# A change to a kernel

A Trainium2 kernel in raw Bass. Each change is traced through the code before it is run; then its result is given, and at the end why.

## The inputs

From the reference program:

~~~python
D_MODEL = 1024
BATCH = 1
SEQ = 256
DEPTH = 2
POOL_WINDOWS = (2, 4, 8, 16)
N_POOL_GROUPS = len(POOL_WINDOWS)
POOL_WIDTH = D_MODEL // 2
POOL_GROUP = POOL_WIDTH // N_POOL_GROUPS
POOL_OUT_GROUP = D_MODEL // N_POOL_GROUPS
ATTN_HEADS = 8
HEAD_DIM = 64
ATTN_WIDTH = ATTN_HEADS * HEAD_DIM
MOBA_BLOCK = 256
MOBA_TOPK = 3
Q_CHUNK = 16
N_BRANCHES = 2
IN_WIDTH = POOL_WIDTH + 3 * ATTN_WIDTH + N_BRANCHES * D_MODEL
PEER_HEADS = 8
PEER_NKEYS = 128
PEER_EXPERTS = PEER_NKEYS * PEER_NKEYS
PEER_QDIM = 256
PEER_HALF = PEER_QDIM // 2
PEER_TOPK = 16
TOKEN_CHUNK = 128
EPS = 1e-6
kernel_name = "hybrid_pool_moba_peer_trunk"
_drawn_inputs = setup_inputs
def setup_inputs(seed: int = 0) -> dict:
    key = jax.random.key(seed)
    ks = jax.random.split(key, 14)
    f = jnp.float32
    nrm = lambda k_, shape, s: jax.random.normal(k_, shape, f) * s
    return {
        "x": nrm(ks[0], (BATCH, SEQ, D_MODEL), 1.0),
        "mix_norm": 1.0 + nrm(ks[1], (DEPTH, D_MODEL), 0.02),
        "w_in": nrm(ks[2], (DEPTH, D_MODEL, IN_WIDTH), D_MODEL ** -0.5),
        "w_pool": nrm(ks[3], (DEPTH, N_POOL_GROUPS, POOL_GROUP, POOL_OUT_GROUP), POOL_GROUP ** -0.5),
        "pool_scale": 1.0 + nrm(ks[4], (DEPTH, D_MODEL), 0.02),
        "w_attn_up": nrm(ks[5], (DEPTH, ATTN_WIDTH, D_MODEL), ATTN_WIDTH ** -0.5),
        "w_out": nrm(ks[6], (DEPTH, D_MODEL, D_MODEL), D_MODEL ** -0.5),
        "ffn_norm": 1.0 + nrm(ks[7], (DEPTH, D_MODEL), 0.02),
        "peer_wq": nrm(ks[8], (DEPTH, D_MODEL, PEER_HEADS * PEER_QDIM), D_MODEL ** -0.5),
        "peer_keys": nrm(ks[9], (DEPTH, 2, PEER_NKEYS, PEER_HALF), PEER_HALF ** -0.5),
        "peer_u": nrm(ks[10], (DEPTH, PEER_EXPERTS, D_MODEL), D_MODEL ** -0.5),
        "peer_v": nrm(ks[11], (DEPTH, PEER_EXPERTS, D_MODEL), PEER_HEADS ** -0.5),
        "final_norm": 1.0 + nrm(ks[12], (D_MODEL,), 0.02),
    }
def setup_inputs(seed=0):
    import zlib
    import numpy as np
    out = dict(_drawn_inputs(seed))
    spreads = {}
    factors = {}
    for name, (base, spread) in spreads.items():
        noise = np.random.default_rng([zlib.crc32(name.encode()), seed]).standard_normal(out[name].shape)
        drawn = base * np.exp(spread * noise) if base else spread * noise
        out[name] = __import__('jax').numpy.asarray(drawn.astype(out[name].dtype))
    for name, factor in factors.items():
        out[name] = (out[name] * factor).astype(out[name].dtype)
    return out
~~~

## The kernel

This version passes the check below. Parts that the changes do not touch are left out, as marked.

~~~python
from contextlib import ExitStack
from math import ceil
import numpy as np
import concourse.bass as bass
from concourse import mybir
F32 = mybir.dt.float32
U32 = mybir.dt.uint32
ALU = mybir.AluOpType
ACT = mybir.ActivationFunctionType
AX = mybir.AxisListType
P = 128
S = 256
NT = S // P
D = 1024
KC = D // P
HEADS, DH = 8, 64
WINDOWS = (2, 4, 8, 16)
NG = len(WINDOWS)
GOUT = D // NG
AW = HEADS * DH
NA = AW // P
PH, NK, TOPK = 8, 128, 16
NHP = 2 * PH
HK = PH * TOPK
EXPERTS = NK * NK
EPS = 1e-6
# ... lines 27 to 37 stand in the diff
C_Q, C_K, C_V, C_P, C_GATE = 0, 2, 4, 6, 8
C_UP = C_GATE + 8
C_OUT = C_UP + 2
# ... lines 41 to 47 stand in the diff
NEXT_CHUNKS = (C_K, C_K + 1, C_V, C_V + 1)
HEAD_PAIRS = [(hd, hd + 2) for hd in range(HEADS) if hd % 4 < 2]
HEAD_ORDER = [hd for heads in HEAD_PAIRS for hd in heads]
# ... lines 51 to 56 left out
OUTS = 4
# ... lines 58 to 63 left out
C_END = C_SHORT + NG * REACH
# ... lines 65 to 68 left out
def constants(gains):
# ... lines 70 to 73 left out
    q, k = np.arange(P)[:, None] + (NT - 1) * P, np.arange(S)[None, :]
# ... lines 75 to 78 left out
def weight_chunks(w_in, w_attn_up, w_out, peer_wq):
# ... lines 80 to 83 left out
    w_in = np.concatenate([w_in[:, :, AW:4 * AW], w_in[:, :, :AW], w_in[:, :, 4 * AW:]], axis=2)
# ... lines 85 to 93 left out
def build(nc, consts, chunks, uv, x, side, rows, w_pool, pool_scale, out):
    depth = side.shape[0]
    windows = depth * NT
    with ExitStack() as ctx:
        def sb(name, shape, dt=F32):
            return ctx.enter_context(nc.sbuf_tensor(name, shape, dt))
        def sem(name):
            return ctx.enter_context(nc.semaphore(name))
        cst = sb("cst", [P, C_END])
# ... lines 103 to 109 stand in the diff
        keysT = beside[:, 0:KEYS].rearrange("p (a n) -> p a n", a=2)
        first_gainT = cst[:, C_GAIN:C_DIST].rearrange("p (n k) -> p n k", n=2)
        later_gainT = beside[:, KEYS:].rearrange("p (n k) -> p n k", n=2)
# ... lines 113 to 126 stand in the diff
        ssum = sb("ssum", [P, HEADS])
        srec = sb("srec", [P, HEADS])
        sv = sb("sv", [P, 2, TOPK])
# ... lines 130 to 136 left out
        cmax = sb("cmax", [P, 1])
        gsum = sb("gsum", [P, 1])
        prob = sb("prob", [P, HK])
# ... lines 140 to 145 stand in the diff
        later_kT = soft[:, HEAD_PAIRS[-1][0]:HEAD_PAIRS[-1][1] + 1:2, :]
        tmp = junk = buf2[:, 0:D]
        rinv_all = buf2[:, 0:P]
        merged = buf2[:, D:2 * D]
        mergedT = merged.rearrange("p (k n) -> p k n", n=P)
        ring = sb("ring", [P, RING, 2 * D])
        next_hT_made = ring[:, 0, D:2 * D].rearrange("p (k n) -> p k n", n=P)
        next_hT = buf1[:, D:2 * D].rearrange("p (k n) -> p k n", n=P)
        dots = sb("dots", [P, COLS])
        half_p = sb("half_p", [P, COLS])
        sq = sb("sq", [P, 2])
        arg = sb("arg", [P, 2])
        th = sb("th", [P, 2])
# ... lines 159 to 171 stand in the diff
        tables_in = sem("tables_in")
        side_in = sem("side_in")
        gains_in = sem("gains_in")
        scale_in = sem("scale_in")
        wpool_in = sem("wpool_in")
        out_in = sem("out_in")
# ... lines 178 to 183 stand in the diff
        rinv_copied = sem("rinv_copied")
        wpool_scaled = sem("wpool_scaled")
        smax_done = sem("smax_done")
# ... lines 187 to 196 left out
        expert_ready = sem("expert_ready")
        dve_step = sem("dve_step")
        dot_done = sem("dot_done")
        act_step = sem("act_step")
# ... lines 201 to 210 left out
        def x_of(tile):
            return xs[:, tile * D:(tile + 1) * D]
        def normed(t):
            return buf2[:, t * D:(t + 1) * D]
        def blocks(b):
            return b[:, :].rearrange("p (k n) -> p k n", n=P)
        def when(w, tick):
            return TICKS * (w - 1) + MIX_START + tick
# ... lines 219 to 234 left out
        def head_tick(w, h, step):
            if w == 0:
                return first_heads[h][step]
            return when(w, (last_heads if w == windows - 1 else later_heads)[h] + 2 * step)
        shared = {ceil(chunk_tick(w, c)) for w in range(1, windows) for c in range(CHUNKS)
                  if w > 1 or c not in NEXT_CHUNKS}
# ... lines 241 to 248 left out
        def experts_of(w, h):
            return PH * w + h + 2
        def tensor_rows(t):
            return sum(len(rows_on_tensor(i)) for i in range(t))
        def vector_rows(t):
            return 2 * t - tensor_rows(t)
        def advance(running, tick):
            for mix in running:
                while mix[1] <= tick:
                    mix[1] = next(mix[0], NEVER)
        def streamed(mixes, stream_row):
            running = [[mix, -NEVER] for mix in mixes]
            advance(running, -1)
            for t in range(windows * TICKS):
                for r in range(2):
# ... lines 264 to 269 stand in the diff
        slot_turns = {use: n for n, use in enumerate(slot_order)}
        def early_place(w, c):
            if w == 0:
                return c % (RING - 1), c // (RING - 1)
            i = RING - 1 - len(NEXT_CHUNKS) + NEXT_CHUNKS.index(c)
            return i, len(range(i, EARLY, RING - 1))
        def norm_turn(m):
# ... lines 277 to 294 stand in the diff
                for j in range(4):
                    r = row + 4 * n + j
                    ins = pe.matmul(b[:, j * P:(j + 1) * P], ident[0:G_ROWS, r:r + 1].to_broadcast([G_ROWS, P]),
                                    gains[:, :], start=True, stop=True)
                ins.then_inc(bank_full, 1)
        def tensor_mix(pe, w):
            tile, layer = w % NT, w // NT
# ... lines 302 to 304 left out
            def filled(name, ins):
                ins.then_inc(bank_full, 1)
                return bank_full, job[w, name] + 1
            def turn(name, reader, lo, n, of=tile):
                b = claim(name, reader)
                for j in range(n):
                    ins = pe.transpose(b[:, j * P:(j + 1) * P], x_of(of)[:, (lo + j) * P:(lo + j + 1) * P], ident)
                filled(name, ins)
            def turn_mixed(n):
                lo, blocks_ = ((0, 4), (4, 2), (6, 2))[n]
                pe.wait_ge(x_mixed, OUTS * w + (lo + blocks_) // 2)
                turn(f"g{n}", a_done, lo, blocks_)
# ... lines 317 to 347 left out
            def cols_by(c, name, n, reader=a_done):
                yield due(c)
                b = claim(name, reader)
                for m in range(n):
                    if m:
                        through(c + m - 1, ins)
                        yield due(c + m)
                    wt = weights(c + m)
                    for half in range(2):
                        lo = half * P
                        for k in range(KC):
                            if c == C_Q and m == half == 0 and k % 4 == 0:
                                pe.wait_ge(*read(w, f"h{k // 4}"))
                            ins = pe.matmul(b[:, m * CW + lo:m * CW + lo + P], wt[k][:, lo:lo + P], hT[:, k, :],
                                            start=(k == 0), stop=(k == KC - 1))
                freed[w, c + n - 1] = filled(name, ins)
            def next_keys_values():
# ... lines 365 to 374 left out
                ins.then_inc(bank_full, 1)
# ... lines 376 to 384 left out
                ins.then_inc(bank_full, 1)
                freed[1, C_V + 1] = bank_full, job[1, "v"] + 1
            def first_query():
                wt = weights(C_PQ)
                sides = [claim(f"pq0{'ab'[r]}", a_done) for r in range(2)]
                for n, ks in enumerate((range(4), range(4, 6), range(6, KC))):
                    if n:
                        pe.wait_ge(*read(w, f"g{n}"))
# ... lines 393 to 398 left out
                for r in range(2):
                    pe.wait_ge(*read(w, f"pq0{'ab'[r]}"))
# ... lines 401 to 405 left out
            if w < NT:
                pe.wait_ge(x_in[w], 16)
            else:
                pe.wait_ge(x_final, 2 * (w - NT + 1))
            turn("h0", v_done, 0, 4)
            turn("h1", v_done, 4, 4)
            def spread_rinv(name, m):
                pe.wait_ge(root_done, norm_turn(m) + 1)
                b = claim(name, rinv_copied)
                filled(name, pe.matmul(b[:, 0:P], stat[:, 0, 2:3].to_broadcast([P, P]), ident, start=True, stop=True))
# ... lines 416 to 420 left out
            yield from cols_by(C_Q, "q", 2)
            if w == 0:
                spread_rinv("next_rinv", 2)
            if w != 1:
                yield from cols_by(C_K, "k", 2)
                yield from rows_by(C_V, "v", a_done)
            yield when(w, 11.5 if w == 1 else 11)
            pe.wait_ge(*read(w, "q" if w == 1 else "k"))
            for n, heads in enumerate(HEAD_PAIRS):
                b = claim(f"qk{n}", v_done)
                for m, hd in enumerate(heads):
                    o, c = (hd % 2) * DH, hd // 2
                    for s in range(sources):
                        its = later_kT[o:o + DH, c // 2, (c % 2) * P:(c % 2 + 1) * P] if s else kT[o:o + DH, c, :]
                        ins = pe.matmul(b[:, m * S + s * P:m * S + (s + 1) * P], qT[o:o + DH, c, :], its,
# ... lines 436 to 447 stand in the diff
                b = claim(f"soft{hd // 2}", a_done)
                for m in range(2):
                    for s in range(sources):
                        ins = pe.transpose(b[:, m * S + s * P:m * S + (s + 1) * P],
                                           soft[:, hd + m, s * P:(s + 1) * P], ident)
                filled(f"soft{hd // 2}", ins)
            yield when(w, 20)
            pe.wait_ge(*read(w, "p"))
            pe.wait_ge(wpool_scaled, layer + 1)
            for n in range(2):
                b = claim(f"pool{n}", v_done)
                for j in range(4):
                    g, lo = 2 * n + j // 2, (j % 2) * P
# ... lines 461 to 467 stand in the diff
            for hd in range(HEADS):
# ... lines 469 to 478 stand in the diff
                    pe.wait_ge(*read(w, "o"))
                wt, b = weights(C_UP + n, UPW), claim(f"up{n}", v_done)
# ... lines 481 to 484 left out
                freed[w, C_UP + n] = filled(f"up{n}", ins)
            for n in range(OUTS):
                if w == 0 and n == OUTS - 1:
                    turn_mixed(0)
                yield due(C_OUT + n)
                wt, b = weights(C_OUT + n), claim(f"out{n}", x_mixed)
# ... lines 491 to 494 left out
                freed[w, C_OUT + n] = filled(f"out{n}", ins)
# ... lines 496 to 503 left out
            pe.wait_ge(*read(w, "g0"))
# ... lines 505 to 508 left out
            else:
                pe.wait_ge(*read(w, "g2"))
            for h in range(0 if w else 1, PH):
# ... lines 512 to 516 left out
                pe.wait_ge(*read(w, f"pq{h}"))
                b = claim(f"score{h}", a_done)
# ... lines 519 to 528 left out
        def tensor_row(pe, t, r):
# ... lines 530 to 533 left out
            if last and n == TICKS // 2 and r == 0:
                pe.wait_ge(x_mixed, OUTS * windows)
                pe.wait_ge(dve_summed, vector_rows(t))
                for m in range(2):
                    pe.matmul(ybank[m][:, :], ident, x_of(w % NT)[:, m * BANK:(m + 1) * BANK], start=False, stop=False)
# ... lines 539 to 542 left out
            for m in range(2):
                ins = pe.matmul(ybank[m][:, :], diag[:, nth % DIAGS, :],
                                ring[:, (2 * t + r) % RING, D + m * BANK:D + (m + 1) * BANK],
                                start=(nth == tensor_rows(w * TICKS)),
                                stop=(nth == tensor_rows((w + 1) * TICKS) - 1))
            ins.then_inc(pe_summed, 1)
# ... lines 549 to 556 stand in the diff
                return lambda b: b[:, 0:n * P].rearrange("p (k n) -> p k n", n=P)
            def squares(n):
                act.activation(junk, x_of(tile), ACT.Square, accum_out=stat[:, n, 0:1]).then_inc(ssq_done, 1)
            def root(n):
                act.wait_ge(rinv_done, norm_turn(2 * w + n) + 1)
                act.activation(stat[:, n, 2:3], stat[:, n, 1:2], ACT.Sqrt).then_inc(root_done, 1)
                act.wait_ge(root_done, norm_turn(2 * w + n) + 1)
            def next_norm():
                act.wait_ge(x_in[1], 16)
                act.activation(gates[:, 0:D], x_of(1), ACT.Square, accum_out=stat[:, 0, 0:1]).then_inc(ssq_done, 1)
                act.wait_ge(bank_full, job[0, "rinv"] + 1)
                act.wait_ge(rinv_done, norm_turn(2) + 1)
                act.activation(stat[:, 0, 2:3], stat[:, 0, 1:2], ACT.Sqrt).then_inc(root_done, 1)
            def turned(n):
                b = filled_bank(act, w, f"g{n}")
                for j, k in enumerate((range(4), range(4, 6), range(6, 8))[n]):
                    ins = act.activation(hT[:, k, :], b[:, j * P:(j + 1) * P], ACT.Copy, scale=gain_of(layer)[:, 1, k:k + 1])
# ... lines 574 to 581 stand in the diff
                    act.activation(soft[:, hd, 0:width], soft[:, hd, 0:width], ACT.Exp, bias=smax[:, hd:hd + 1],
                                   accum_out=ssum[:, hd:hd + 1]).then_inc(exp_done, 1)
            def normalise(lo):
                act.wait_ge(srec_done, w + 1)
                for hd in range(lo, lo + 2):
                    act.activation(soft[:, hd, 0:width], soft[:, hd, 0:width], ACT.Copy,
                                   scale=srec[:, hd:hd + 1]).then_inc(soft_done, 1)
            def soft_out(n):
                copy_out(f"soft{n}", softT[:, 2 * n:2 * n + 2, 0:width],
# ... lines 591 to 593 left out
            def keys(w):
                if w % NT == 0:
                    act.activation(kT[:, :, :], blocks(filled_bank(act, w, "k")), ACT.Copy).then_inc(a_done, 1)
                else:
# ... lines 598 to 604 stand in the diff
                if w == 0:
                    act.wait_ge(x_in[0], 16)
                else:
                    act.wait_ge(x_final, 2 * (w - NT + 1))
# ... lines 609 to 614 left out
            copy_out("q", qT[:, :, :], scale=DH ** -0.5)
# ... lines 616 to 625 left out
            if tile:
                act.wait_ge(carry_made, layer + 1)
                act.activation(reached[:, :, 0:REACH], carried, ACT.Copy)
            else:
                act.activation(carried, blocks(filled_bank(act, w, "p"))[:, :, P - REACH:], ACT.Copy
                               ).then_inc(carry_made, 1)
            act.activation(reached[:, :, REACH:], blocks(filled_bank(act, w, "p")), ACT.Copy).then_inc(p_copied, 1)
# ... lines 633 to 638 left out
            gate(0)
# ... lines 640 to 646 left out
            gate(1)
            yield when(w, 20.5)
            soft_out(0)
            yield when(w, 21)
            soft_out(1)
            yield when(w, 21.5)
# ... lines 653 to 663 stand in the diff
                act.activation(warm[:, 1:2], gelu_bias[:, :], ACT.Sqrt)
            yield when(w, 38)
            if w == 0:
                act.wait_ge(ident_in, 16)
                act.wait_ge(merged_done, 2)
                act.wait_ge(*read(w, "next1"))
                act.activation(next_hT, next_hT_made, ACT.Copy).then_inc(next_moved, 1)
# ... lines 671 to 678 left out
            if w:
                act.wait_ge(x_mixed, OUTS * (w + 1))
# ... lines 681 to 683 left out
                else:
                    act.wait_ge(*read(w - 1, "gain1"))
                squares(1)
            yield when(w, 43)
            if w == 0:
                copy_out("pq0a", pqT[:, 0:1, :], first(1))
                copy_out("pq0b", pqT[:, 1:2, :], first(1))
                root(1)
                copy_out("score0a", score[:, 0:1, :], first(1), scale=stat[:, 1, 2:3])
                copy_out("score0b", score[:, 1:2, :], first(1), scale=stat[:, 1, 2:3])
            else:
                root(1)
            for h in range(0 if w else 1, PH):
                yield score_tick(w, h) - (0 if w else 0.5)
                copy_out(f"pq{h}", pqT[:, 2 * h:2 * h + 2, :], first(2))
                yield score_tick(w, h) + (1 if w else 0.5)
                copy_out(f"score{h}", score[:, 2 * h:2 * h + 2, :], first(2), scale=stat[:, 1, 2:3])
                if w == 0 and h == 1:
                    top(act, 0, 0)
# ... lines 703 to 708 stand in the diff
                           accum_out=gsum[:, 0:1]).then_inc(top_exp, 1)
        def scalar_tops(act, w):
# ... lines 711 to 720 stand in the diff
            if n % (TOPK // 2) == r == 0:
                act.wait_ge(prob_ready, PH * w + n // (TOPK // 2) + 1)
            act.wait_ge(dot_done, 2 * t + r + 1)
            act_stepped(act.activation(sq[:, r:r + 1], dots[:, c:c + 1], ACT.Square))
            act.activation(half_p[:, c:c + 1], dots[:, c:c + 1], ACT.Copy, scale=prob[:, 2 * n + r:2 * n + r + 1])
            act.wait_ge(act_step, act_steps[0])
            act_stepped(act.activation(arg[:, r:r + 1], sq[:, r:r + 1], ACT.Identity, scale=0.044715 * GELU_C,
                                       bias=gelu_bias[:, 0:1]))
            act.wait_ge(act_step, act_steps[0])
            act_stepped(act.activation(th[:, r:r + 1], arg[:, r:r + 1], ACT.Tanh, scale=dots[:, c:c + 1]))
            act.wait_ge(act_step, act_steps[0])
            ins = act.activation(wgt[:, c:c + 1], th[:, r:r + 1], ACT.Identity, scale=half_p[:, c:c + 1],
# ... lines 733 to 736 left out
            act_stepped(ins)
            nth = tensor_rows(t) + rows_on_tensor(t).index(r)
            act.wait_ge(act_step, act_steps[0])
            if nth >= DIAGS:
                act.wait_ge(pe_summed, nth - DIAGS + 1)
            act.activation(diag[:, nth % DIAGS, :], ident, ACT.Copy, scale=wgt[:, c:c + 1]).then_inc(diag_done, 1)
        steps = [0]
        def step(ins):
            ins.then_inc(dve_step, 1)
            steps[0] += 1
        def settle(dve):
            dve.wait_ge(dve_step, steps[0])
# ... lines 749 to 754 left out
        def vector_mix(dve, w):
            tile, layer = w % NT, w // NT
            width = (tile + 1) * P
            def bank(name):
# ... lines 759 to 784 left out
            def maximum():
                dve.tensor_scalar(cmax[:, :], cv[:, 0:1], -1.0, None, ALU.mult).then_inc(cmax_done, 1)
# ... lines 787 to 796 left out
            def pick_side(a, lo, n, hot):
                best = hot.shape[2]
                these = slice(lo, lo + n)
# ... lines 800 to 807 left out
            def experts(h, lo, n):
                these = slice(lo, lo + n)
# ... lines 810 to 812 left out
                dve.tensor_scalar(expert[:, h * TOPK + lo:h * TOPK + lo + n], picked[:, 0, these],
                                  float(layer * EXPERTS), None, ALU.add).then_inc(expert_ready, 1)
            def one_hot(h):
                return score[:, 2 * h:2 * h + 2, :].rearrange("p a (k i) -> p (a k) i", i=TOPK)
            def first_experts():
                for r in range(2):
                    dve.wait_ge(*read(w, f"score0{'ab'[r]}"))
# ... lines 820 to 828 left out
            def weigh_heads(h):
                mine = prob[:, h * TOPK:(h + 1) * TOPK]
# ... lines 831 to 833 left out
                dve.tensor_scalar(mine, mine, gsum[:, 0:1], 0.5, ALU.mult, ALU.mult).then_inc(prob_ready, 1)
            def copy_rinv(name):
                dve.tensor_copy(rinv_all[:, :], bank(name)[:, 0:P]).then_inc(rinv_copied, 1)
                dve.wait_ge(*read(w, name))
            def norm_half(dst, name, half):
                b = bank(f"{name}{half}")
                for j in range(4):
                    k = 4 * half + j
                    ins = dve.scalar_tensor_tensor(out=dst[:, k, :], in0=b[:, j * P:(j + 1) * P],
# ... lines 843 to 857 left out
            if w == 0:
# ... lines 859 to 862 left out
                dve.wait_ge(*read(w, "next1"))
                dve.wait_ge(tables_in, 16)
            for n, heads in enumerate(HEAD_PAIRS):
                yield when(w, 13 + n / 2)
                b = bank(f"qk{n}")
                for m, hd in enumerate(heads):
                    slope = 2.0 ** (-8.0 * (hd + 1) / HEADS)
                    ins = dve.scalar_tensor_tensor(
# ... lines 871 to 873 left out
                dve.wait_ge(*read(w, f"qk{n}"))
# ... lines 875 to 890 left out
            if tile == 0:
                for g, wide in enumerate(WINDOWS):
                    lo = REACH - wide + 1
                    step(dve.tensor_tensor(reached[:, g, lo:lo + REACH], reached[:, g, lo:lo + REACH],
                                           cst[:, C_SHORT + g * REACH:C_SHORT + (g + 1) * REACH], ALU.mult))
                settle(dve)
            b = bank("p")
            for g, wide in enumerate(WINDOWS):
                lo = REACH - wide + 1
                ins = dve.scalar_tensor_tensor(out=mT[:, g, :], in0=reached[:, g, lo:lo + P], scalar=1.0 / wide,
                                               in1=b[:, g * P:(g + 1) * P], op0=ALU.mult, op1=ALU.subtract)
            ins.then_inc(v_done, 1)
            if tile == 0:
                yield when(w, 18)
                dve.wait_ge(wpool_in, 16 * (layer + 1))
                if layer == 0:
                    dve.wait_ge(scale_in, 16)
                    dve.tensor_tensor(wpool[:, :, :], wpool[:, :, :],
                                      ring[:, 0, 0:D].rearrange("p (g o) -> p g o", o=GOUT),
                                      ALU.mult).then_inc(wpool_scaled, 1)
                else:
                    for n in range(2):
                        dve.tensor_tensor(wpool[:, 2 * n:2 * n + 2, :], wpool[:, 2 * n:2 * n + 2, :],
                                          bank(f"scale{n}")[:, :].rearrange("p (g o) -> p g o", o=GOUT),
                                          ALU.mult).then_inc(v_done, 1)
                    dve.wait_ge(*read(w, "scale1"))
                    dve.sem_inc(wpool_scaled, 1)
            for n in range(2):
                yield when(w, 25 + n / 2)
                if n == 0:
# ... lines 921 to 927 stand in the diff
                yield when(w, 28 + n / 2)
# ... lines 929 to 935 stand in the diff
                dve.tensor_tensor(merged[:, cols], merged[:, cols], tmp[:, cols], ALU.add).then_inc(merged_done, 1)
            for n in range(OUTS):
                yield when(w, 33 + 1.5 * n)
                part = x_of(tile)[:, n * CW:(n + 1) * CW]
                dve.scalar_tensor_tensor(out=part, in0=bank(f"out{n}")[:, 0:CW], scalar=0.5, in1=part,
                                         op0=ALU.mult, op1=ALU.add).then_inc(x_mixed, 1)
            yield when(w, 42)
            if w == 0:
                dve.wait_ge(x_mixed, OUTS)
                dve.scalar_tensor_tensor(out=tmp, in0=x_of(tile), scalar=1.0, in1=x_of(tile), op0=ALU.mult,
                                         op1=ALU.mult, accum_out=stat[:, 1, 0:1]).then_inc(ssq_done, 1)
            inverse_mean(dve, 2 * w + 1)
            if w == 0:
# ... lines 949 to 956 left out
                for a in range(2):
                    pick_side(a, 8, 8, tmp[:, 0:P].rearrange("p (k i) -> p k i", i=TOPK))
                experts(0, 8, 8)
            for h in range(0 if w else 1, PH):
                yield head_tick(w, h, 0) - 0.5
                dve.wait_ge(*read(w, f"score{h}"))
# ... lines 963 to 975 left out
        def hand_over(dve, w):
            if w:
                dve.wait_ge(dot_done, HK * w)
            dve.wait_ge(root_done, norm_turn(2 * w + 1) + 1)
# ... lines 980 to 988 stand in the diff
                dve.scalar_tensor_tensor(out=tok[:, cols], in0=x_of(w % NT)[:, cols], scalar=stat[:, 1, 2:3],
                                         in1=filled_bank(dve, w, f"gain{n}")[:, :], op0=ALU.mult,
                                         op1=ALU.mult).then_inc(v_done, 1)
            dve.wait_ge(*read(w, "gain1"))
        def dot(dve, g):
            at = g % COLS
            dve.wait_ge(row_landed[g % RING], 16 * (g // RING + 1))
            dve.scalar_tensor_tensor(out=ring[:, g % RING, 0:D], in0=ring[:, g % RING, 0:D], scalar=1.0,
                                     in1=tok[:, :], op0=ALU.mult, op1=ALU.mult,
                                     accum_out=dots[:, at:at + 1]).then_inc(dot_done, 1)
        def weighted(dve, t, r):
# ... lines 1000 to 1003 left out
            else:
                dve.wait_ge(x_mixed, OUTS * (w + 1))
            total, c = x_of(w % NT), (2 * t + r) % COLS
            dve.scalar_tensor_tensor(out=total, in0=ring[:, (2 * t + r) % RING, D:2 * D], scalar=wgt[:, c:c + 1],
                                     in1=total, op0=ALU.mult, op1=ALU.add).then_inc(dve_summed, 1)
        def close(dve, w):
            dve.wait_ge(dve_summed, vector_rows(TICKS * (w + 1)))
            dve.wait_ge(pe_summed, tensor_rows(TICKS * (w + 1)))
            for m in range(2):
                part = x_of(w % NT)[:, m * BANK:(m + 1) * BANK]
                dve.tensor_tensor(part, part, ybank[m][:, :], ALU.add).then_inc(x_final, 1)
        def close_last(dve):
            t = windows * TICKS - 1
            dve.wait_ge(pe_summed, tensor_rows(t))
            for r in range(2):
# ... lines 1019 to 1022 left out
                for m in range(2):
                    part = x_of((windows - 1) % NT)[:, m * BANK:(m + 1) * BANK]
                    ins = dve.scalar_tensor_tensor(
# ... lines 1026 to 1042 left out
        def final_scalar(act, tile):
# ... lines 1044 to 1047 left out
            act.activation(gates[:, 0:D], x_of(tile), ACT.Square, accum_out=stat[:, tile, 0:1]).then_inc(ssq_done, 1)
# ... lines 1049 to 1051 left out
            act.activation(stat[:, tile, 2:3], stat[:, tile, 1:2], ACT.Sqrt).then_inc(root_done, 1)
            act.wait_ge(root_done, 2 * windows + tile + 1)
            act.wait_ge(gained, 2 * tile + 1)
            act.activation(normed(tile)[:, 0:BANK], normed(tile)[:, 0:BANK], ACT.Copy,
                           scale=stat[:, tile, 2:3]).then_inc(normed_a, 1)
        def final_vector(dve, tile):
            dve.wait_ge(x_final, 2 * (windows - NT + tile + 1))
            for n in range(2):
                cols = slice(n * BANK, (n + 1) * BANK)
                dve.tensor_tensor(normed(tile)[:, cols], x_of(tile)[:, cols],
                                  filled_bank(dve, windows, f"final{n}")[:, :], ALU.mult).then_inc(gained, 1)
# ... lines 1063 to 1067 left out
            dve.tensor_scalar(normed(tile)[:, BANK:D], normed(tile)[:, BANK:D], stat[:, tile, 2:3], None,
                              ALU.mult).then_inc(normed_v, 1)
# ... lines 1070 to 1072 left out
        with nc.Block(no_gpsimd_drain=True) as block:
# ... lines 1074 to 1098 left out
            def _(pool):
                for g in range(windows * HK):
                    w, at = g // HK, g % HK
                    if g == 0:
                        pool.wait_ge(expert_ready, 1)
                    elif g == 8:
                        pool.wait_ge(expert_ready, 2)
                    elif at % TOPK == 0:
                        pool.wait_ge(expert_ready, experts_of(w, at // TOPK))
                    if g == 0:
                        pool.wait_ge(next_moved, 1)
                    if RING - len(NEXT_CHUNKS) <= g < RING:
                        pool.wait_ge(*freed[1, NEXT_CHUNKS[g - RING]])
# ... lines 1112 to 1122 left out
            def _(sp):
                def chunk(w, c):
                    if c in HELD_CHUNKS:
                        if w % NT:
                            return
                        if w:
                            sp.wait_ge(*freed[w - 1, c])
                        dst, landed = held[:, c - C_UP, :], held_landed[c - C_UP]
                    elif early(w, c):
                        i, before = early_place(w, c)
                        if before:
                            sp.wait_ge(*freed[0, i + (before - 1) * (RING - 1)])
# ... lines 1135 to 1140 stand in the diff
                    sp.dma_start(dst, chunks[w // NT, c, :, :]).then_inc(landed, 16)
                def heads(layer):
                    sp.wait_ge(bank_full, job[NT * layer - 1, f"score{PH - 1}"] + 1)
                    sp.dma_start(beside[:, :], side[layer]).then_inc(side_in, 16)
                    sp.wait_ge(bank_full, job[NT * layer - 1, "gain1"] + 1)
                    sp.dma_start(gains[:, :], rows[layer]).then_inc(gains_in, 16)
                for t in range(NT):
                    sp.dma_start(x_of(t), x[0, t * P:(t + 1) * P, :]).then_inc(x_in[t], 16)
                for w in range(windows):
                    tile, layer = w % NT, w // NT
# ... lines 1151 to 1157 stand in the diff
                        if tile == 0 and c == C_P:
                            if layer:
                                sp.wait_ge(bank_full, job[w - 1, "pool1"] + 1)
                                sp.wait_ge(*read(w - 1, "pool1"))
                            sp.dma_start(wpool[:, :, :], w_pool[layer]).then_inc(wpool_in, 16)
                            if layer == 0:
                                sp.dma_start(ring[:, 0, 0:D], pool_scale[0:1, :].to_broadcast([P, D])
                                             ).then_inc(scale_in, 16)
                    if w == 0:
# ... lines 1167 to 1173 stand in the diff
                        sp.wait_ge(done, t + 1)
                        sp.dma_start(out[0, t * P:(t + 1) * P, cols], normed(t)[:, cols]).then_inc(out_in, 16)
                sp.wait_ge(out_in, 16 * 2 * NT)
def kernel(**inputs):
    import concourse.bacc as bacc
    from concourse.bass_utils import run_bass_kernel_spmd
# ... lines 1180 to 1182 left out
    laid = {
        "consts": constants(side[0, :, KEYS:]),
        "chunks": weight_chunks(a["w_in"], a["w_attn_up"], a["w_out"], a["peer_wq"]),
        "uv": np.concatenate([a["peer_u"], a["peer_v"]], axis=2).reshape(-1, 2 * D),
# ... lines 1187 to 1193 left out
    for name, v in laid.items():
        v = np.ascontiguousarray(v)
        arrays[f"in_{name}"] = v
        args.append(nc.dram_tensor(f"in_{name}", v.shape, mybir.dt.from_np(v.dtype), kind="ExternalInput").ap())
    out = nc.dram_tensor("trunk_out", (1, S, D), F32, kind="ExternalOutput").ap()
# ... lines 1199 to 1201 left out
~~~

## The check

Each version is built for the chip and then run in the instruction-level simulator with its race detector on. The run must end, and the outputs must be finite and agree with the reference within bounds. A version can fail by a data race, a semaphore race, a deadlock, NaN or inf, wrong values, a read of memory that it has not written, or a refusal by the build. The simulator fills memory that was never written with NaN and refuses most reads of bytes that still belong to an earlier tile. The race detector takes semaphore waits and drains, with what follows from them, as order. Queue order serves between TensorE's matmuls and transposes, except in the row-tile case below; on another engine it does not order a compute instruction's write after an earlier compute instruction's read, whatever the distance. It also counts as data races, when nothing orders them, two engines on one PSUM bank and 32-partition quadrant, reads included; two matmuls from different row tiles of one tiling mode into one bank and quadrant; and two Pool instructions in which different Q7 cores both read or both write the same 16 partitions, the cores being counted from each operand's start partition. A wait on an engine's compute instruction covers its earlier compute instructions. Most reads of SBUF or PSUM bytes last written under another tensor's name are refused, padding included.

## Change 1, to the kernel above

~~~diff
--- before.py
+++ after.py
@@ -27,11 +27,13 @@
 LOWEST = -3.0e38
 MASKED = -1.0e30
 BANK = 512
+GATE_AT = (1, 2, 3, 0)
 GELU_C = (2.0 / np.pi) ** 0.5
 MIX_START = 3
 CHUNK_TICKS = (5, 6, 7, 8, 9, 10, 12, 13, 14, 15, 17, 18, 20, 21, 23, 24, 25, 26, 31, 32.5, 34, 35.5,
                42, 45, 48, 51, 54, 57, 60, 63)
 EASY = range(29, 46)
+FIRST_NARROW = "score0b"
 CW = 256
 CHUNK = KC * CW
 UPW = 512
@@ -41,7 +43,7 @@
 C_PQ = C_OUT + 4
 CHUNKS = C_PQ + 8
 W_SLOTS = 2
-HELD = 12
+HELD = 13
 HELD_CHUNKS = range(C_UP, C_UP + HELD)
 SLOT_CHUNKS = [c for c in range(CHUNKS) if c not in HELD_CHUNKS]
 EARLY = C_UP
@@ -103,7 +105,6 @@
         ident = cst[:, C_ID:C_ID + P]
         iota16 = cst[:, C_IOTA:C_IOTA + TOPK]
         xs = sb("xs", [P, NT * D])
-        tok = sb("tok", [P, D])
         hT = sb("hT", [P, KC, P])
         gains = sb("gains", [G_ROWS, P])
         beside = sb("beside", [P, SIDE])
@@ -113,14 +114,16 @@
         wpool = sb("wpool", [P, NG, GOUT])
         held = sb("held", [P, HELD, CHUNK])
         wring = sb("wring", [P, W_SLOTS, CHUNK])
+        first_gain = wring[:, 1, 0:D]
         carry = sb("carry", [P, NG * REACH])
         carried = carry[:, :].rearrange("p (g n) -> p g n", n=REACH)
-        v_sb = sb("v_sb", [P, NT * AW])
+        v_sb = sb("v_sb", [P, AW])
         kT = sb("kT", [P, NA, P])
         mix = sb("mix", [P, NG * (REACH + P)])
         qT = oT = mix[:, 0:NA * P].rearrange("p (a n) -> p a n", n=P)
         reached = mix[:, :].rearrange("p (g n) -> p g n", n=REACH + P)
         mT = reached[:, :, 0:P]
+        next_v = mix[:, 0:AW]
         stat = sb("stat", [P, 2, 3])
         warm = sb("warm", [P, 3])
         smax = sb("smax", [P, HEADS])
@@ -140,6 +143,7 @@
         expert = sb("expert", [P, HK], U32)
         buf1 = sb("buf1", [P, 2 * D])
         gates = buf1[:, :]
+        later_v = buf1[:, GATE_AT[NG - 1] * BANK:(GATE_AT[NG - 1] + 1) * BANK]
         pqT = score = buf1[:, :].rearrange("p (a n) -> p a n", a=NHP)
         buf2 = sb("buf2", [P, HEADS * S])
         soft = softT = buf2[:, :].rearrange("p (h n) -> p h n", h=HEADS)
@@ -159,13 +163,16 @@
         wgt = sb("wgt", [P, COLS])
         diag = sb("diag", [P, DIAGS, P])
         gelu_bias = sb("gelu_bias", [P, 1])
-        banks = [ctx.enter_context(nc.psum_tensor(f"bank{i}", [P, BANK], F32)) for i in range(6)]
+        banks = [ctx.enter_context(nc.psum_tensor(f"bank{i}", [P, BANK], F32)) for i in range(4)]
+        tok = ctx.enter_context(nc.psum_tensor("tok", [P, D], F32))
+        banks += [tok[:, n * BANK:(n + 1) * BANK] for n in range(2)]
         ybank = [ctx.enter_context(nc.psum_tensor(f"ybank{i}", [P, BANK], F32)) for i in range(2)]
         row_landed = [sem(f"row_landed{i}") for i in range(RING)]
         held_landed = [sem(f"held_landed{i}") for i in range(HELD)]
         w_landed = [sem(f"w_landed{i}") for i in range(W_SLOTS)]
         early_landed = [sem(f"early_landed{i}") for i in range(1, RING)]
         gain_spread = sem("gain_spread")
+        first_gained = sem("first_gained")
         next_moved = sem("next_moved")
         x_in = [sem(f"x_in{t}") for t in range(NT)]
         ident_in = sem("ident_in")
@@ -178,6 +185,7 @@
         w_used = sem("w_used")
         bank_full = sem("bank_full")
         a_done, v_done = sem("a_done"), sem("v_done")
+        gate_done = sem("gate_done")
         ssq_done = sem("ssq_done")
         rinv_done = sem("rinv_done")
         root_done = sem("root_done")
@@ -264,6 +272,7 @@
                     stream_row(t, r)
                     advance(running, t - (1 - r) / 2)
         job, reads, freed = {}, [], {}
+        lies_in, last_in = [], {}
         def early(w, c):
             return w == 0 and c < EARLY or w == 1 and c in NEXT_CHUNKS
         slot_order = [(w, c) for w in range(windows) for c in SLOT_CHUNKS if not early(w, c)]
@@ -277,18 +286,24 @@
             return {1: 2, 2: 1}.get(m, m)
         def filled_bank(engine, w, name):
             engine.wait_ge(bank_full, job[w, name] + 1)
-            return banks[job[w, name] % len(banks)]
+            return banks[lies_in[job[w, name]]]
+        def bank_read(n):
+            return reads[n], sum(d is reads[n] for d in reads[:n + 1])
         def read(w, name):
-            done = reads[job[w, name]]
-            return done, sum(d is done for d in reads[:job[w, name] + 1])
+            return bank_read(job[w, name])
         def claimed(pe, w, name, reader):
             n = len(reads)
+            these = range(len(banks) if (0, FIRST_NARROW) not in job else 4)
+            kept = [last_in.get(i) for i in these if last_in.get(i) in (job.get((w, "gain0")), job.get((w, "gain1")))]
+            i = min((i for i in these if last_in.get(i) not in kept or last_in.get(i) is None),
+                    key=lambda i: last_in.get(i, -1))
             job[w, name] = n
             reads.append(reader)
-            if n >= len(banks):
-                done = reads[n - len(banks)]
-                pe.wait_ge(done, sum(d is done for d in reads[:n - len(banks) + 1]))
-            return banks[n % len(banks)]
+            lies_in.append(i)
+            if i in last_in:
+                pe.wait_ge(*bank_read(last_in[i]))
+            last_in[i] = n
+            return banks[i]
         def everywhere(pe, w, row, name):
             for n in range(2):
                 b = claimed(pe, w, f"{name}{n}", v_done)
@@ -436,12 +451,12 @@
                                         start=True, stop=True)
                 filled(f"qk{n}", ins)
             yield from cols_by(C_P, "p", 2, v_done)
-            yield from cols_by(C_GATE, "gate0", 2)
+            yield from cols_by(C_GATE, "gate0", 2, gate_done)
             yield when(w, 16)
             if tile == 0 and layer:
                 pe.wait_ge(gains_in, 16 * (layer + 1))
                 everywhere(pe, w, G_POOL, "scale")
-            yield from cols_by(C_GATE + 2, "gate1", 2)
+            yield from cols_by(C_GATE + 2, "gate1", 2, gate_done)
             yield when(w, 19)
             pe.wait_ge(soft_done, HEADS * (w + 1))
             for hd in range(0, HEADS, 2):
@@ -461,7 +476,7 @@
                     ins = pe.matmul(b[:, j * P:(j + 1) * P], wpool[:, g, lo:lo + P], mT[:, g, :],
                                     start=True, stop=True)
                 filled(f"pool{n}", ins)
-            yield from cols_by(C_GATE + 4, "gate2", 2)
+            yield from cols_by(C_GATE + 4, "gate2", 2, gate_done)
             yield when(w, 23)
             pe.wait_ge(*read(w, "soft3"))
             b = claim("o", a_done)
@@ -469,10 +484,10 @@
                 o, c = (hd % 2) * DH, hd // 2
                 for s in range(sources):
                     ins = pe.matmul(b[o:o + DH, c * P:(c + 1) * P],
-                                    v_sb[:, s * AW + hd * DH:s * AW + (hd + 1) * DH],
+                                    (later_v if s else v_sb)[:, hd * DH:(hd + 1) * DH],
                                     softT[:, hd, s * P:(s + 1) * P], start=(s == 0), stop=(s == sources - 1))
             filled("o", ins)
-            yield from cols_by(C_GATE + 6, "gate3", 2)
+            yield from cols_by(C_GATE + 6, "gate3", 2, gate_done)
             for n in range(2):
                 yield due(C_UP + n)
                 if n == 0:
@@ -549,8 +564,8 @@
         def scalar_mix(act, w):
             tile, layer = w % NT, w // NT
             width = (tile + 1) * P
-            def copy_out(name, dst, view=blocks, func=ACT.Copy, scale=1.0):
-                act.activation(dst, view(filled_bank(act, w, name)), func, scale=scale).then_inc(a_done, 1)
+            def copy_out(name, dst, view=blocks, func=ACT.Copy, scale=1.0, done=a_done):
+                act.activation(dst, view(filled_bank(act, w, name)), func, scale=scale).then_inc(done, 1)
             def flat(b):
                 return b[:, :]
             def first(n):
@@ -574,8 +589,11 @@
                 ins.then_inc(a_done, 1)
             def gate(c):
                 if w:
-                    act.wait_ge(expert_ready, experts_of(w - 1, 2 * c + 1))
-                copy_out(f"gate{c}", gates[:, c * BANK:(c + 1) * BANK], flat, ACT.Tanh, 0.5)
+                    act.wait_ge(expert_ready, experts_of(w - 1, 2 * GATE_AT[c] + 1))
+                if c == NG - 1:
+                    act.wait_ge(bank_full, job[w, "o"] + 1)
+                q = GATE_AT[c]
+                copy_out(f"gate{c}", gates[:, q * BANK:(q + 1) * BANK], flat, ACT.Tanh, 0.5, gate_done)
             def exps(n):
                 for hd in HEAD_PAIRS[n]:
                     act.wait_ge(smax_done, HEADS * w + HEAD_ORDER.index(hd) + 1)
@@ -598,7 +616,9 @@
                     act.activation(later_kT, filled_bank(act, w, "k")[:, :].rearrange("p (a n) -> p a n", n=S),
                                    ACT.Copy).then_inc(a_done, 1)
             def values(w):
-                mine = v_sb[:, w % NT * AW:(w % NT + 1) * AW]
+                if w > 1 and w % NT:
+                    act.wait_ge(expert_ready, experts_of(w - 1, 2 * GATE_AT[NG - 1] + 1))
+                mine = (v_sb[:, :], next_v, v_sb[:, :], later_v)[w]
                 act.activation(mine, filled_bank(act, w, "v")[:, :], ACT.Copy).then_inc(a_done, 1)
             if w != 1:
                 yield when(w, 1)
@@ -653,11 +673,11 @@
             soft_out(2)
             yield when(w, 22)
             soft_out(3)
-            yield when(w, 23)
-            gate(2)
             yield when(w, 24)
             copy_out("o", oT[:, :, :])
             yield when(w, 26)
+            gate(2)
+            yield when(w, 26.5)
             gate(3)
             yield when(w, 30)
             if w == 0:
@@ -703,6 +723,15 @@
                     keys(1)
                     yield 1
                     values(1)
+            if w == 0:
+                yield 6.5
+                act.wait_ge(expert_ready, experts_of(0, 2 * GATE_AT[NG - 1] + 1))
+                act.wait_ge(a_done, read(1, "v")[1])
+                act_stepped(act.activation(later_v, next_v, ACT.Copy))
+        act_steps = [0]
+        def act_stepped(ins):
+            ins.then_inc(act_step, 1)
+            act_steps[0] += 1
         def top(act, w, h):
             act.wait_ge(cmax_done, PH * w + h + 1)
             act.activation(prob[:, h * TOPK:(h + 1) * TOPK], cv[:, :], ACT.Exp, bias=cmax[:, 0:1],
@@ -711,10 +740,6 @@
             for h in range(0 if w else 1, PH):
                 yield head_tick(w, h, 1) + 0.5
                 top(act, w, h)
-        act_steps = [0]
-        def act_stepped(ins):
-            ins.then_inc(act_step, 1)
-            act_steps[0] += 1
         def scalar_row(act, t, r):
             w, n = t // TICKS, t % TICKS
             c = (2 * t + r) % COLS
@@ -921,7 +946,8 @@
                     dve.wait_ge(bank_full, job[w, "o"] + 1)
                     dve.wait_ge(*read(w, "gate1"))
                 cols = slice(n * BANK, (n + 1) * BANK)
-                dve.scalar_tensor_tensor(out=merged[:, cols], in0=gates[:, cols], scalar=1.0,
+                q = GATE_AT[n]
+                dve.scalar_tensor_tensor(out=merged[:, cols], in0=gates[:, q * BANK:(q + 1) * BANK], scalar=1.0,
                                          in1=bank(f"pool{n}")[:, :], op0=ALU.add, op1=ALU.mult).then_inc(v_done, 1)
             dve.wait_ge(*read(w, "pool1"))
             for n in range(2):
@@ -929,7 +955,8 @@
                 if n == 0:
                     dve.wait_ge(*read(w, "gate3"))
                 cols = slice(n * BANK, (n + 1) * BANK)
-                dve.scalar_tensor_tensor(out=tmp[:, cols], in0=gates[:, D + n * BANK:D + (n + 1) * BANK], scalar=1.0,
+                q = GATE_AT[2 + n]
+                dve.scalar_tensor_tensor(out=tmp[:, cols], in0=gates[:, q * BANK:(q + 1) * BANK], scalar=1.0,
                                          in1=bank(f"up{n}")[:, :], op0=ALU.add, op1=ALU.mult).then_inc(v_done, 1)
                 settle(dve)
                 dve.wait_ge(*read(w, f"up{n}"))
@@ -980,9 +1007,11 @@
             dve.wait_ge(x_mixed, OUTS * (w + 1))
             if w == 0:
                 dve.wait_ge(gain_spread, 16)
-                step(dve.scalar_tensor_tensor(out=tok[:, :], in0=x_of(0), scalar=stat[:, 1, 2:3], in1=tok[:, :],
-                                              op0=ALU.mult, op1=ALU.mult))
-                settle(dve)
+                for i in range(4, len(banks)):
+                    dve.wait_ge(*bank_read(last_in[i]))
+                dve.scalar_tensor_tensor(out=tok[:, :], in0=x_of(0), scalar=stat[:, 1, 2:3], in1=first_gain,
+                                         op0=ALU.mult, op1=ALU.mult).then_inc(first_gained, 1)
+                dve.wait_ge(first_gained, 1)
                 return
             for n in range(2):
                 cols = slice(n * BANK, (n + 1) * BANK)
@@ -1135,6 +1164,8 @@
                         dst, landed = ring[:, i + 1, :], early_landed[i]
                     else:
                         n = slot_turns[w, c]
+                        if n == 1:
+                            sp.wait_ge(first_gained, 1)
                         if n >= W_SLOTS:
                             sp.wait_ge(*freed[slot_order[n - W_SLOTS]])
                         dst, landed = wring[:, n % W_SLOTS, :], w_landed[n % W_SLOTS]
@@ -1151,7 +1182,7 @@
                     for c in range(CHUNKS):
                         if tile == 0 and layer and c == 0:
                             heads(layer)
-                        if w != 1 or c not in NEXT_CHUNKS:
+                        if (w != 1 or c not in NEXT_CHUNKS) and (w or slot_turns.get((w, c)) != 1):
                             chunk(w, c)
                         if w == 0 and c == C_V:
                             sp.dma_start(cst[:, C_DIST:], consts[:, C_DIST:]).then_inc(tables_in, 16)
@@ -1167,7 +1198,9 @@
                         for c in NEXT_CHUNKS:
                             chunk(1, c)
                         spread = rows[0:1, G_FFN:G_FFN + KC, :].rearrange("o k n -> o (k n)").to_broadcast([P, D])
-                        sp.dma_start(tok[:, :], spread).then_inc(gain_spread, 16)
+                        sp.dma_start(first_gain, spread).then_inc(gain_spread, 16)
+                        if slot_order[1][0] == 0:
+                            chunk(*slot_order[1])
                 for t in range(NT):
                     for n, done in enumerate((normed_a, normed_v)):
                         cols = slice(n * BANK, (n + 1) * BANK)
~~~

### Trace

1. The hunks, in order.
   - Constants: `GATE_AT = (1, 2, 3, 0)`, `FIRST_NARROW`, and `HELD` 12 to 13.
   - SBUF `tok` goes. `first_gain = wring[:, 1, 0:D]`. `v_sb` halves to [P, AW]. `next_v = mix[:, 0:AW]`. `later_v` is `buf1[:, 0:512]`.
   - PSUM: four banks, a two-bank `tok`, two slices of `tok` appended to `banks`, and two `ybank`.
   - New semaphores `first_gained` and `gate_done`.
   - `claimed` picks the least recently claimed bank, four only after `score0b`. `lies_in` and `last_in` are new.
   - The gate claims use `gate_done`. The `o` matmul reads `later_v` for s=1. `gate(2)` moves from tick 23 to 26, and `gate(3)` to 26.5.
   - `values` gets four destinations, and a copy `next_v` to `later_v` is added. `act_stepped` moves up.
   - `merged` and `tmp` read the permuted quarters. `hand_over` for w=0 writes PSUM `tok` from `first_gain`. `sp` delays the slot-1 chunk.

2. Space. SBUF changes per partition: `tok` frees 4096 B, `v_sb` frees 512*4 = 2048 B, and `held` grows by one CHUNK = 8*256*4 = 8192 B. Net growth is 2048 B. The total cannot be formed, since RING, COLS and SIDE are not printed. PSUM: 4 + 2 + 2 banks of 2 KiB make 8, which is exactly the 16 KiB per partition the Trainium skill gives.

3. `HELD_CHUNKS` becomes range(C_UP, C_UP+13): C_UP = 16, C_OUT = 18, C_PQ = 22, CHUNKS = 30, so it covers 16..28. `SLOT_CHUNKS` is 0..15 and 29. `early(0, c)` covers c<16, so `slot_order` starts (0,29), then w=1 without chunks 2..5: (1,0), (1,1), (1,6) and on. Hence `slot_turns[0,29]` = 0 and `slot_turns[1,0]` = 1. `slot_order[1]` is (1,0), whose window is 1.

4. Is (1,0) loaded once? The loop's new condition skips `chunk` only where w is 0 and the turn is 1; no w=0 chunk has turn 1. `if slot_order[1][0] == 0` is false. So (1,0) is issued in the w=1 loop, after `sp.wait_ge(first_gained, 1)`. The spread into `first_gain` (slot 1) is issued earlier, at w=0's end. No earlier chunk uses slot 1, and `first_gained` follows the read. The DMA order is closed by that wait. The semaphore for the spread is `gain_spread`, separate from `w_landed`. There is no cycle: `first_gained` needs only window 0, while (1,0) serves the window-1 mix, which runs during the window-0 rows.

5. Does a later use of slot 0 wait? n=2 waits `freed[slot_order[0]]` = `freed[0,29]`, registered by the query code in the left-out lines; the same dictionary served turns before. Slot 29 was a slot chunk before too (held was 16..27, so 28 and 29 were slots). The form of the wait does not change.

6. `claimed`. For job n: `these` is 6 banks until `(0,"score0b")` is in `job`, so `score0b` itself may still take a wide bank, as may every earlier job. Afterwards banks 0..3 only. `kept` holds `last_in.get(i)` equal to the jobs of gain0/gain1 of the same w. If those jobs do not exist, `job.get` gives None and an empty bank yields None in `kept`; the filter lets that through with `or last_in.get(i) is None`. The key for an empty bank is -1, so it is chosen first. The wait is `bank_read(last_in[i])`, the previous user's reader.

7. Is that count right? `reads[n]` is a semaphore object and the count is of that same semaphore through n, by `is`. This requires the readers' increments to come in claim order per semaphore. The gates now move: `gate(2)` is at 26, after `copy_out("o")` at 24, though the gate2 claim precedes `o`. With `a_done` that would break the count; `gate_done` gives the four gates their own order 0,1,2,3. `a_done` without gates then runs q, k, v, soft0..3, o: in claim order. For v_done nothing changes.

8. Who waits on gates by `read`? `dve.wait_ge(*read(w, "gate1"))` gives (gate_done, 4w+2), and gate3 gives 4w+4. The gate1 wait also used to cover other ACT work only through 'a_done' order; a wait on an ACT instruction covers its earlier ones, so gate1's completion still covers all before it. `gate` increments `gate_done` through `done`. Closed. `exps`, `keys`, `turned` stay on `a_done`.

9. Deadlock over banks: at tick 23 the PE claims `o` and then gate3 among 4 banks for w>=1. Claims in order from there: soft0..3, pool0, pool1, gate2, o, gate3, up0, up1. LRU over four banks: pool0 reuses soft0's, pool1 soft1's, gate2 soft2's, o soft3's, gate3 pool0's, up0 pool1's, up1 gate2's, out0 o's, out1 gate3's. gate3 waits for the read of pool0, at DVE tick 25. That DVE step needs `gate1` and the `o` job filled. `o` is issued before gate3 on the PE, so it is available. ACT `gate(2)` needs gate2 filled: yes. ACT `gate(3)` at 26.5 needs gate3's fill. up0 waits for pool1 (tick 25.5). up1 waits for gate2 (tick 26), and gate(2) needs nothing later. Nothing in this chain points back.

10. Scale jobs (w=2) sit between gate0 and gate1. Order there: qk0..3, p, gate0, scale0, scale1, gate1, soft0. With four banks gate0 takes qk1's, scale0 qk2's, scale1 qk3's, gate1 p's, soft0 gate0's, soft1 scale0's. gate1 waits for p's v_done at DVE tick 16 or so; scale's reader runs at tick 18; soft1 then waits for scale0's v_done. DVE at 18 needs `wpool_in`, whose DMA waits for w-1's pool1. gate0 (ACT) waits `expert_ready` of window w-1. No loop shows.

11. Does `expert_ready` in `gate` still match? `GATE_AT[c]` for c=0 is 1: waits `experts_of(w-1, 3)`, i.e. quarter 1 of buf1 (columns 512..1023) is score heads 2 and 3 (256 columns per head). Head 3's scores read; right. c=1: quarter 2, heads 4, 5, wait experts of 5. c=2: quarter 3, heads 6, 7. c=3: quarter 0, heads 0, 1, wait 1. Experts of later heads imply earlier by counting. But do the gates arrive before head 3..5 picks are done? That mix's heads are scored in the previous mix, from tick 43 on, all before the next window's rows. `later_heads` is not printed in full, but mixes overlap: window w's head picks may run into window w's rows, while gates of w+1 run at MIX_START + 14 or so. If gate0 at that tick needs head 3's pick that DVE makes later, a cycle could come: DVE waits for ACT? In-order emission by tick puts both in a consistent global order; the old wait for gate0 was head 1, and now head 3. Gate(1) earlier waited head 3, now head 5. Heads' pick ticks are in `first_heads`, `later_heads` and `last_heads`, left out. The `Q` gathering of experts for head h is needed by row 8h, and the rows precede the next mix's tick by about that amount: tick when(w+1, 14) = row 17 or so of w, and head 3's rows start at 24. So the picks could lie close to the gates. Which is which cannot be read.

12. `later_v` = quarter 0 of buf1. For tile 1, `values` writes it at w=3 after experts of (2, head 1), and for w=1 the copy behind `yield 6.5` waits `experts_of(0, 1)`. The PE reads `later_v` in `o` of w=1 and w=3. Then `gate(3)` overwrites quarter 0; the line `act.wait_ge(bank_full, job[w, "o"] + 1)` orders it after the matmuls. RAW for PE: at w=1 `o` must see the copy, which increments only `act_step`. The PE waits `read(w, "soft3")`, an `a_done` by an ACT instruction after the copy in ACT order, if the copy precedes tick 22. That wait covers earlier ACT ones. Closed.

13. `next_v` lies in `mix` columns 0..511, shared with `qT`, `oT`, `mT`, `reached`. When is it written? `values(1)` runs in scalar_mix(0), generator tail, at tick 1. By then window 0's pool matmuls reading `mT` and `up` reading `oT` must be done. The writer waits for bank `v` of w=1, whose matmuls are PE instructions from `next_keys_values`, placed late, after up0/up1 of w=0. PE completes in program order, so a fill of `v` implies these reads are over. The next write of `mix`, qT of w=1 at `copy_out("q")`, must follow the copy's read: a WAR and WAW on ACT, which queue order does not cover.

14. Does a wait cover that? The copy is `act_stepped` with `act_step`. `copy_out("q")` of w=1 waits only `bank_full` for q. scalar_row's next `act.wait_ge(act_step, act_steps[0])` comes between if a tensor row is run between the two: every scalar row waits on `act_step`, `act_steps[0]` being the count including the copy. The copy follows `yield 6.5` (row 6, r=0). Window 1's `copy_out("q")` is at when(1, 11) = tick 14 with MIX_START 3. Between the copy and `copy_out("q")` there are several rows with scalar work, and a wait on `act_step` at each. Closed by `act.wait_ge(act_step, act_steps[0])` in `scalar_row`.

15. The moved `act_stepped`: its definition now precedes `top`, yet `scalar_mix` calls it inside a generator run later. Both are locals of `build`, so the closure resolves.

16. `tok` in PSUM. `hand_over(0)` waits readers of the last jobs in banks 4 and 5 through `bank_read(last_in[i])`. `len(banks)` is 6. PE writes to those banks by earlier jobs completed before their readers. After `score0b`, no job takes them. The write waits `gain_spread` and root. The ALU has in1 from SBUF, output F32 to PSUM across two banks, 1024 columns; in `dot`, in0 is SBUF and in1 PSUM: one PSUM tensor input, legal. For w>=1 `hand_over` reads the `gain` bank and `x`, writes `tok`: one PSUM input. TensorE writes ybank and 0..3 only, so no collision.

17. Name question: banks 4, 5 are views of the tensor `tok`, so bytes are under that name. The dot's read at `tok[:, :]` follows the write: `first_gained` wait, or `read(w, "gain1")`. WAR at w>=1: `dve.wait_ge(dot_done, HK * w)` covers... HK = 128 rows of each window, dots of the previous window. Closed.

18. `kept` with gain0/gain1: the same window's later jobs avoid the two gain banks, leaving 2 for heads' pq and score. After window w+1 begins, `job.get((w,..))` differs, so the banks return and wait v_done of gain reads, which `hand_over` makes in order. But the v_done order: gain's v_done increments come in `hand_over(w)`, after the `v_done` steps of vector_mix w; are v_done claims (h0, h1, up) after gains in the same w? After gains come pq and score, all `a_done`. Window w+1's v_done claims follow. In order.

19. Weighed: every new overlay traced has a closing line. The riskiest is `next_v` in `mix` before `copy_out("q")`, closed by the `act_step` waits of the scalar rows; next the gate order against the heads' picks, whose ticks are left out. The forecast is a pass.

Verdict before the run: it passes the check (chance of passing: 73 in 100).

### Result

The version passed the check. It also gave the right result on a Trainium2 chip.

## Why change 1 passed

A near version failed with a data race:

~~~text
RaceCondition: Single-core race (core 0)
WRITE(buf2) without proper synchronization with prior op READ(buf2) which is DVE instruction #106, but this WRITE is only synchronized with DVE instructions through #100.
Prior Instruction I-10254 : DVE TensorScalarPtr wait:S[a_done]>=17 out=[dt.float32@tok_set:[[1024, 128], [1, 1024]]] in=[dt.float32@xs_set:[[2048, 128], [1, 1024]], dt.float32@stat_set+5:[[6, 128], [1, 1]], dt.float32@buf2_set+1024:[[2048, 128], [1, 1024]]] op0=AluOpType.mult reverse0=False op1=AluOpType.mult reverse1=False apply_transpose=False is_tensor_scalar_addr=False is_scalar_tensor_tensor=True is_tensor_tensor_scan=False negate_second_output=False  update:S[dve_step]++1
[cut]
~~~

From that version to this one (the hunks that bear on the fault; 13 others are left out):

~~~diff
--- before.py
+++ after.py
@@ -115,4 +115,5 @@
         held = sb("held", [P, HELD, CHUNK])
         wring = sb("wring", [P, W_SLOTS, CHUNK])
+        first_gain = wring[:, 1, 0:D]
         carry = sb("carry", [P, NG * REACH])
         carried = carry[:, :].rearrange("p (g n) -> p g n", n=REACH)
@@ -171,4 +173,5 @@
         early_landed = [sem(f"early_landed{i}") for i in range(1, RING)]
         gain_spread = sem("gain_spread")
+        first_gained = sem("first_gained")
         next_moved = sem("next_moved")
         x_in = [sem(f"x_in{t}") for t in range(NT)]
@@ -997,7 +1010,7 @@
                 for i in range(4, len(banks)):
                     dve.wait_ge(*bank_read(last_in[i]))
-                step(dve.scalar_tensor_tensor(out=tok[:, :], in0=x_of(0), scalar=stat[:, 1, 2:3], in1=merged,
-                                              op0=ALU.mult, op1=ALU.mult))
-                settle(dve)
+                dve.scalar_tensor_tensor(out=tok[:, :], in0=x_of(0), scalar=stat[:, 1, 2:3], in1=first_gain,
+                                         op0=ALU.mult, op1=ALU.mult).then_inc(first_gained, 1)
+                dve.wait_ge(first_gained, 1)
                 return
             for n in range(2):
@@ -1152,4 +1165,6 @@
                     else:
                         n = slot_turns[w, c]
+                        if n == 1:
+                            sp.wait_ge(first_gained, 1)
                         if n >= W_SLOTS:
                             sp.wait_ge(*freed[slot_order[n - W_SLOTS]])
@@ -1184,6 +1199,7 @@
                             chunk(1, c)
                         spread = rows[0:1, G_FFN:G_FFN + KC, :].rearrange("o k n -> o (k n)").to_broadcast([P, D])
-                        sp.wait_ge(*freed[0, C_OUT + OUTS - 1])
-                        sp.dma_start(merged, spread).then_inc(gain_spread, 16)
+                        sp.dma_start(first_gain, spread).then_inc(gain_spread, 16)
+                        if slot_order[1][0] == 0:
+                            chunk(*slot_order[1])
                 for t in range(NT):
                     for n, done in enumerate((normed_a, normed_v)):
~~~

The fragile place is the window-0 gain row, which needs 1024 columns until `hand_over` has multiplied it into `tok`. Here it lies in `first_gain = wring[:, 1, 0:D]`. The multiply increments `first_gained`, and `if n == 1:` with `sp.wait_ge(first_gained, 1)` holds back the first weight DMA into slot 1, chunk (1, 0).

The near version spread the row into `merged` instead. Its message names that multiply, I-10254: the output is `tok_set`, the last input `buf2_set+1024`, the update `dve_step`. A later WRITE(buf2) was synchronized with DVE only through #100, while the read is #106. `settle(dve)` made DVE itself wait, but no other engine.

The cut message does not name the writer. Likely it is ACT in `keys(1)`: `later_kT` is heads 5 and 7 of `soft`, columns 1280 to 1535 and 1792 to 2047 of `buf2`, inside `merged`'s 1024 to 2047. The new version has no such read of `buf2`.

The deciding rule comes from the check and the message: a write that follows another engine's read needs a wait that covers that read.

The trace in hindsight. The forecast was right. Step 4 decided it: it traced the slot-1 DMA to `sp.wait_ge(first_gained, 1)`, although step 19 named `next_v` as riskiest.

False: step 11, "all before the next window's rows". The last entry of `CHUNK_TICKS` is 63; `MIX_START` adds 3, giving 66, while a window is HK / 2 = 64 ticks. By those numbers the last head's query falls two ticks into the next window; its next sentences already allow for that overlap.

Also false: step 8, "`exps`, `keys`, `turned` stay on `a_done`". `exps` increments `exp_done`; only the other two use `a_done`. And step 14, "(row 6, r=0)": `yield 6.5` comes after the head loop, whose last yield is 11.5, so `advance(running, t - (1 - r) / 2)` reaches the copy at t = 12, r = 0, after that row. Neither changes the outcome, since scalar rows still come between the copy and window 1's `copy_out("q")`.

Step 11 left the picks' ticks open, step 13's "placed late" rested on left-out PE lines, and steps 10 and 18 partly did. The pass settles for this build that the gate waits form no deadlock and that the `mix` overlay raises no race.

To carry over. When a short-lived row moves into a shared buffer, list every later writer of those exact columns on any engine or queue, and check that waits or drains order each after the last read; a wait on the reading engine alone does not serve a writer on another engine.
